# A change to a kernel

A Trainium2 kernel in raw Bass. Each change is traced through the code before it is run; then its result is given, and at the end why.

## The inputs

From the reference program:

~~~python
D_MODEL = 1024
BATCH = 1
SEQ = 1024
DEPTH = 1
HEAD_DIM = 64
N_ATT_HEADS = 6
N_KV_GROUPS = 2
ATT_WIDTH = N_ATT_HEADS * HEAD_DIM
KV_WIDTH = N_KV_GROUPS * HEAD_DIM
N_IDX_HEADS = 8
IDX_DIM = 32
TOPK_MAX = 256
Q_BLOCK = 128
CONV_CHANNELS = 384
SHORT_CONV_K = 3
N_CROSS_HEADS = 4
CROSS_WIDTH = N_CROSS_HEADS * HEAD_DIM
MEM_LEN = 256
N_BRANCHES = 3
D_FF = 2816
FFN_CONV_K = 3
ROPE_THETA = 500000.0
ROPE_FRACTION = 4
NORM_EPS = 1e-6
PROJ_SIZES = (ATT_WIDTH, KV_WIDTH, KV_WIDTH, N_IDX_HEADS * IDX_DIM, IDX_DIM, N_IDX_HEADS,
              3 * CONV_CHANNELS, CROSS_WIDTH, N_BRANCHES * D_MODEL)
PROJ_WIDTH = sum(PROJ_SIZES)
N_MIXERS = 2
N_MEM = 256
MEM_HEADS = 4
MEM_HD = 64
SB_HEADS = 12
SB_HD = 64
SB_BLOCK = 128
HG_HEADS = 6
HG_DK = 128
HG_DV = 128
HG_CHUNK = 64
D_FF_2 = 4 * D_MODEL
D_MIX = SB_HEADS * SB_HD + MEM_HEADS * MEM_HD
SB_PROJ = 3 * SB_HEADS * SB_HD + MEM_HEADS * MEM_HD
N_LAYERS_A = (DEPTH + N_MIXERS - 1) // N_MIXERS
LN_EPS = 1e-5
def setup_inputs(seed=0):
    out = dict(first_inputs(seed))
    for name, value in second_inputs(seed + 1).items():
        if name != "x":
            out[name + "_2"] = value
    return out
def setup_inputs(seed=0):
    import zlib
    import numpy as np
    out = dict(_drawn_inputs(seed))
    spreads = {}
    factors = {'b_gate': 8.0, 'g_mem': 8.0, 'g_ffn': 4.074, 'g_final': 2.702, 'ln_ffn_b_2': 2.782}
    for name, (base, spread) in spreads.items():
        noise = np.random.default_rng([zlib.crc32(name.encode()), seed]).standard_normal(out[name].shape)
        drawn = base * np.exp(spread * noise) if base else spread * noise
        out[name] = __import__('jax').numpy.asarray(drawn.astype(out[name].dtype))
    for name, factor in factors.items():
        out[name] = (out[name] * factor).astype(out[name].dtype)
    return out
~~~

## The kernel

This version passes the check below. Parts that the changes do not touch are left out, as marked.

~~~python
from contextlib import ExitStack
import numpy as np
import concourse.bass as bass
from concourse import mybir
F32 = mybir.dt.float32
F32R = mybir.dt.float32r
ACT = mybir.ActivationFunctionType
ALU = mybir.AluOpType
AX = mybir.AxisListType
P = 128
S = 1024
D = 1024
KB = D // P
TB = S // P
MEM = 256
# ... lines 16 to 24 left out
EPS_RMS, EPS_LN = 1e-6, 1e-5
ALPHA = 2.0 ** 0.25
SCALE = HD ** -0.5
# ... lines 28 to 78 left out
    first, last = DSA_X0[s - 2] - 1, DSA_X0[s - 1] - 2
    return first + (last - first) * j // (REP - 1)
LOGITS_AT = {}
for _n in range(REP * DSA_LEAD, REP * DSA_STEPS):
    LOGITS_AT.setdefault(logits_at(_n // REP, _n % REP), []).append(_n)
# ... lines 84 to 90 stand in the diff
    return [(r + a * half, r + (1 - a) * half, half) for r in range(0, rows, step) for a in range(2)]
HEAD_STEPS = 12
# ... lines 93 to 132 left out
def cols(h):
    return slice(0, S) if h is None else slice(512 * h, 512 * h + 512)
# ... lines 135 to 137 left out
def squares_before(norm, k=0, h=None):
    return sum(len(pieces(n)) for n in range(1, norm)) + (place(norm, k, h) if k else 0)
def added_before(norm, k=0, h=None):
    return (sum(1 <= p[0] < KB - 2 for n in range(1, norm) for p in pieces(n))
            + (sum(1 <= p[0] < KB - 2 for p in pieces(norm)[:place(norm, k, h)]) if k else 0))
def summed_before(norm, k=0, h=None):
    return added_before(norm, k, h) - added_before(3)
def halves_before(norm, k=0):
# ... lines 146 to 160 left out
def build(nc, io, out):
    with ExitStack() as ctx:
        base = (nc.sbuf_base + 31) // 32 * 32
        def at(name, shape, dtype, kib):
            return nc.alloc_sbuf_tensor_at(name, shape, dtype, offset=base + int(kib * 1024))
        def sem(name):
            return ctx.enter_context(nc.semaphore(name))
        def pair(name):
            return [sem(f"{name}{s}") for s in range(2)]
        raw = at("raw", [P, RAW, D], F32, 0)
        w_hi = at("w_hi", [P, 2, D], F32R, 8)
        w_lo = at("w_lo", [P, 2, D], F32R, 16)
        a_hi = at("a_hi", [P, KB, S], F32R, 24)
# ... lines 174 to 180 stand in the diff
        zero = at("zero", [P, 8], F32, 111.75)
        Y0 = 112
# ... lines 183 to 191 left out
        x_squares = at("x_squares", [P, KB, 512], F32, Y0 + 74)
        mem_squares = at("mem_squares", [P, KB, MEM], F32, Y0 + 90)
        m_hi = at("m_hi", [P, KB, MEM], F32R, Y0 + 74)
        m_lo = at("m_lo", [P, KB, MEM], F32R, Y0 + 82)
# ... lines 196 to 198 left out
        km_f = at("km_f", [P, 2, MEM], F32, Y0 + 94)
        vm_f = at("vm_f", [P, 2, MEM], F32, Y0 + 96)
        vm_t = at("vm_t", [P, 2, MEM], F32, Y0 + 90)
        m_in = at("m_in", [P, KB, MEM], F32, Y0 + 98)
# ... lines 203 to 216 left out
        x_res = at("x_res", [P, KB, S], F32, Y0)
# ... lines 218 to 241 left out
        t3_lo, t3_low_end = at("t3_lo", [P, 3, 512], F32R, Y0 + 32), at("t3_low_end", [P, 512], F32R, 105)
# ... lines 243 to 253 stand in the diff
        std, rstd = tiny[:, 32:40], tiny[:, 40:48]
        best = tiny[:, 48:96].rearrange("p (b e) -> p b e", e=8)
        taps_act, taps_dve = tiny[:, 96:96 + 6 * FG], tiny[:, 128:128 + 6 * FG]
        wi_f = tiny[:, 160:160 + TB * IDX_H].rearrange("p (i h) -> p i h", h=IDX_H)
        dense = ctx.enter_context(nc.psum_tensor("dense", [P, 2, S], F32))
        side = ctx.enter_context(nc.psum_tensor("side", [P, 2, S], F32))
# ... lines 260 to 264 left out
        x_loaded = [[sem(f"x_loaded{h}{c}") for c in range(4)] for h in range(2)]
# ... lines 266 to 279 stand in the diff
        y2_low = sem("y2_split_by_pool")
# ... lines 281 to 388 left out
        def _(sp):
            sp.dma_start(small[:, :], io["small"]).then_inc(consts_in, 16)
            for name in tuple(MATRICES)[:2]:
                sp.dma_start(mats[name][:, :], io[name]).then_inc(consts_in, 16)
# ... lines 393 to 398 left out
            for name in tuple(MATRICES)[2:]:
                sp.dma_start(mats[name][:, :], io[name]).then_inc(tables_in, 16)
# ... lines 401 to 410 left out
            for h in range(2):
                for k in range(KB):
                    sp.wait_ge(shifted, KB * (2 + h) + k + 1)
                    sp.dma_start(out[:, k, cols(h)], x_res[:, k, cols(h)]).then_inc(out_stored, 16)
# ... lines 415 to 417 left out
        def _(pool):
            def split(t, r, loads):
                pool.wait_ge(weights_loaded[r], loads)
                pool.tensor_tensor(w_hi[:, r % 2, :], raw[:, r, :], zero[:, 0:1].broadcast_to([P, D]), ALU.add).then_inc(weights_rounded, 1)
# ... lines 422 to 497 left out
            def pair_pieces(f):
# ... lines 499 to 507 left out
                pool.tensor_tensor(f_sum[:, :], w21, w22, ALU.add).then_inc(w_combined, 1)
# ... lines 509 to 546 left out
            def weight_pieces(i, c):
# ... lines 548 to 556 left out
                pool.tensor_tensor(w_sum, w21, w22, ALU.add).then_inc(w_combined, 1)
# ... lines 558 to 570 left out
            def weight_group(i):
# ... lines 572 to 584 left out
                for n in range(1, KB // 2):
# ... lines 586 to 589 left out
                    pool.tensor_tensor(w_hi[:, r, :], raw[:, r, :], zero[:, 0:1].broadcast_to([P, D]), ALU.add).then_inc(weights_rounded, 1)
# ... lines 591 to 598 left out
        def _(pe):
# ... lines 600 to 647 left out
            def first_two(t, u, ready, sums=None, spread=None, sums_at=2, spread_at=6, lag=4):
# ... lines 649 to 664 left out
                for m in range(2):
                    for b in range(KB):
                        if m == 0:
# ... lines 668 to 705 stand in the diff
                    pe.wait_ge(weights_split, t + m + 1)
# ... lines 707 to 712 left out
                half_product(t + 1, half_bank(norm, KB - 1, 1), a_hi, a_lo, 1, 0, KB, KB).then_inc(tile_done, 1)
# ... lines 714 to 724 stand in the diff
            for t in range(T_KI, T_MEM):
# ... lines 726 to 730 left out
                if t == 2:
# ... lines 732 to 736 left out
                    pe.wait_ge(mem_scaled, KB)
                    emptied(pe, T_KI)
                    for b in range(TB):
                        last = pe.matmul(side[:, 0, b * IDX_H:b * IDX_H + IDX_H], T[:, 0, b * P:b * P + P],
                                         small[:, SMALL["pick_wi"]:SMALL["pick_wi"] + IDX_H], start=True, stop=True,
                                         skip_group_check=True)
                    last.then_inc(wi_turned, 1)
            def memory_block(t, b):
# ... lines 745 to 748 left out
                last = product(t % 2, halves(dense, t % 2, MEM if own else S), m_hi if own else a_hi, m_lo if own else a_lo,
# ... lines 750 to 1064 left out
            def scores(n):
# ... lines 1066 to 1078 left out
                pe.matmul(z, qs_lo[:, s, q], ks[:, s, k], start=False, stop=True, skip_group_check=True).then_inc(z_ready, 1)
# ... lines 1080 to 1088 left out
            def values(u):
# ... lines 1090 to 1099 left out
                pe.matmul(o, sv[:, head % 3, kb, :], wt_lo[:, u % 2, c0:512], start=False, stop=group_end(u) is not None,
                          skip_group_check=True).then_inc(pv_done, 1)
# ... lines 1102 to 1226 left out
        def _(act):
            met_n = [0]
            def square(norm, k, h, u):
# ... lines 1230 to 1232 left out
                act.activation(T[:, k % 2 if k else 3, cols(h)], x_res[:, k, cols(h)], ACT.Square).then_inc(squares, 1)
            def round_first(t):
                act.wait_ge(tile_done, t - 1)
                act.wait_ge(weights_loaded[t % RAW], 16 * (t // RAW) + 16)
# ... lines 1237 to 1250 stand in the diff
            def normed_high(k, h):
                act.wait_ge(scaled, KB * (2 + h) + k + 1)
                act.activation(a_hi[:, k, cols(h)], normed(k, h), ACT.Copy).then_inc(parts["h2"][0], 1)
            def shift(norm, k, h, bias, which):
                act.wait_ge(scaled, KB * (2 * norm + h) + k + 1)
                act.activation(x_res[:, k, cols(h)], third(k)[:, cols(h)], ACT.Identity, bias=par(bias, k)).then_inc(shifted, 1)
                if which is not None:
                    act.drain()
                    act.activation(a_hi[:, k, cols(h)], x_res[:, k, cols(h)], ACT.Copy).then_inc(parts[which][0], 1)
            act.wait_ge(consts_in, CONSTS)
            def square_input(k, h):
                act.wait_ge(x_loaded[h][k // 2], 16)
                act.activation(x_squares[:, k, :] if h else T[:, k // 2, cols(k % 2)], x_in[:, k, cols(h)], ACT.Square
                               ).then_inc(x_squared, 1)
            for k in range(KB):
                square_input(k, 0)
# ... lines 1267 to 1279 stand in the diff
            for k in range(KB):
                act.activation(mem_squares[:, k, :], m_in[:, k, :], ACT.Square).then_inc(mem_squared, 1)
            def swap_rows(t):
                act.drain()
                for to, at_row, rows in swaps(t):
                    act.dma_start(T[to:to + rows, 3 - t % 2, :], T[at_row:at_row + rows, t % 2, :]).then_inc(swapped[t % 2], 16)
# ... lines 1286 to 1296 left out
            for t in range(T_KI, T_MEM):
# ... lines 1298 to 1300 left out
                act.activation(T[:, t % 2, :], dense[:, t % 2, :], ACT.Copy).then_inc(sums_free[t % 2], 1)
# ... lines 1302 to 1309 stand in the diff
                    swap_rows(t)
                if 2 <= t < T_K + 2:
                    stack_high(t - 2)
            def memory_copy(t, u, n, qc):
                act.wait_ge(tile_done, t + 1)
                dst, width = (km_f[:, n, :], MEM) if n < 2 else (vm_t[:, n - 2, :], MEM) if n < 4 else (qc[:, n - 4, :], S)
# ... lines 1316 to 1329 left out
            def second_exponentials(n):
# ... lines 1331 to 1333 left out
                for q in range(4):
                    e = 4 * (n % 2) + q
                    last = act.activation(T[:, n % 2, q * MEM:q * MEM + MEM], side[:, 0, q * MEM:q * MEM + MEM],
                                          ACT.Exp, bias=neg_max[:, e:e + 1], scale=SCALE,
                                          accum_out=row_sum[:, e:e + 1])
# ... lines 1339 to 1395 left out
            def round_queries(s):
# ... lines 1397 to 1399 left out
                act.activation(qq[group_rows(g), s % DSA_QUERIES, :, :], q_f[group_rows(g), :, i * P:i * P + P], ACT.Copy,
                               scale=-SCALE).then_inc(q_high, 1)
# ... lines 1402 to 1432 left out
            def exponentials(n):
                e = n % 8
                act.wait_ge(d_least, n + 1)
                act.activation(strip_of(n), strip_of(n), ACT.Exp, bias=row_least[:, e:e + 1], scale=-1.0,
                               accum_out=row_sum[:, e:e + 1]).then_inc(d_exp, 1)
# ... lines 1438 to 1466 left out
            for j in range(KB):
# ... lines 1468 to 1471 left out
                if j in (KB // 2 - 2, KB - 2):
                    half = slice(0, KB // 2) if j < KB // 2 else slice(KB // 2, KB)
                    act.dma_start(x_res[:, half, :], io["x_t"][:, half, :]).then_inc(x_back, 16)
            for k in range(KB - 2):
                square(1, k, None, T_WO)
# ... lines 1477 to 1483 stand in the diff
                if k == 3:
                    round_first(T_FF + 1)
                if k == 4:
# ... lines 1487 to 1493 stand in the diff
                for c in range(2):
# ... lines 1495 to 1498 left out
                    act.activation(T[:, slot, :], dense[:, t % 2, :], ACT.Copy, scale=tap(f, c, 0)).then_inc(tap_ready, 1)
# ... lines 1500 to 1534 left out
            def gate_tap(f, h):
# ... lines 1536 to 1538 left out
                act.activation(T[:, 2, cols(h)], T[:, 0, cols(h)], ACT.Copy, scale=tap(f, 0, 0)).then_inc(tap_ready, 1)
            def value_tap(f, h):
                act.wait_ge(product_ready, f)
                if h:
                    act.wait_ge(quad_taken, 3 * (f - FF_PLAIN) + 2)
                    act.activation(T[:, 3, cols(1)], T[:, 1, cols(1)], ACT.Copy, scale=tap(f, 1, 0)).then_inc(tap_ready, 1)
# ... lines 1545 to 1602 left out
            memory_copy(T_KV2, U_KV2, 0, None)
# ... lines 1604 to 1611 stand in the diff
            memory_copy(T_KV2 + 2, U_KV2 + 2, 2, None)
            for h in range(2):
                for k in range(KB):
                    high(2, k, h, x_res[:, k, :], "x2")
# ... lines 1616 to 1620 left out
            act.dma_start(spill_x, x_res[:, :, :]).then_inc(x_spilled, 16)
            def take_q(p, half, heads=range(2)):
# ... lines 1623 to 1627 left out
                for e in heads:
                    if 2 * p + e >= 3:
                        act.wait_ge(z_ready, HEAD_STEPS * (2 * p + e - 2))
                    for d in range(2):
                        last = act.activation(qs_hi[HD * d:HD * d + HD, (2 * p + e) % 3, x], src[HD * e:HD * e + HD, :], ACT.Copy,
                                              scale=SCALE)
# ... lines 1634 to 1666 left out
            for n in range(STICK_STEPS + PV_LAG + 1):
# ... lines 1668 to 1672 left out
                if n == STICK_STEPS:
                    act.dma_start(x_res[:, 0:2, :], spill_x[:, 0:2, :]).then_inc(x_returned[0], 16)
                    act.dma_start(x_res[:, 2:KB, :], spill_x[:, 2:KB, :]).then_inc(x_returned[1], 16)
# ... lines 1676 to 1710 left out
                square(3, k, None, U_OUT2)
# ... lines 1712 to 1718 stand in the diff
                if k == 3:
                    round_first(T_FF2 + 1)
                if k == 4:
# ... lines 1722 to 1728 stand in the diff
                for f in range(FG):
# ... lines 1730 to 1805 left out
            for k in range(KB // 2, KB):
# ... lines 1807 to 1813 stand in the diff
                if k == 2:
# ... lines 1815 to 1822 stand in the diff
            act.wait_ge(out_stored, 2 * KB * 16)
            meet(act, "act", met_n)
        @block.vector
        def _(dve):
            met_n = [0]
            def add_square(norm, k, h):
# ... lines 1829 to 1832 left out
                dve.tensor_tensor(T[:, 3, c], T[:, 3, c], T[:, k % 2, c], ALU.add).then_inc(added, 1)
            def add_residual(norm, k, h, u):
# ... lines 1835 to 1838 left out
                if k > 1:
# ... lines 1840 to 1866 stand in the diff
                dve.reciprocal(rstd[:, b], std[:, b]).then_inc(rstd_ready, 1)
            def scale_part(norm, k, h, src, dst, gain, used=None):
                c = cols(h)
                if k == 0:
                    dve.wait_ge(spread_ready, 2 * norm + h + 1)
                if used is not None and k >= 3:
                    dve.wait_ge(used, k - 2 + KB * h)
                dve.scalar_tensor_tensor(dst[:, c], src[:, c], par(gain, k), side[:, 0 if norm >= 3 else 1, c], ALU.mult, ALU.mult
                                         ).then_inc(scaled, 1)
            def low_part(k, h, src, which):
                c = cols(h)
# ... lines 1878 to 1884 stand in the diff
                if k >= 3:
                    dve.wait_ge(shifted, KB * (2 * (norm - 3) + h) + k - 2)
                scale_part(norm, k, h, x_res[:, k, :], third(k), gain)
# ... lines 1888 to 1890 left out
            def scale_input(k, h):
# ... lines 1892 to 1907 stand in the diff
                    low_part(k - 1, 1, x_in[:, k - 1, :], "h")
# ... lines 1909 to 1925 stand in the diff
                                         ).then_inc(mem_scaled, 1)
# ... lines 1927 to 1930 left out
            def rotate(t, dst, rows=P):
                tab, r, c, other = 0 if t < T_K else 2, slice(0, rows), t % 2, 3 - t % 2
                dve.wait_ge(swapped[c], 16 * sum(len(swaps(u)) for u in range(c, t + 1, 2)))
                dve.tensor_tensor(T[r, other, :], T[r, other, :], rope_tab[r, tab + 1, :], ALU.mult)
                dve.tensor_tensor(dst, T[r, c, :], rope_tab[r, tab, :], ALU.mult)
                dve.drain()
                return dve.tensor_tensor(dst, dst, T[r, other, :], ALU.add)
# ... lines 1938 to 1950 left out
            dve.tensor_copy(tiny[:, 160:160 + TB * IDX_H], side[:, 0, 0:TB * IDX_H])
# ... lines 1952 to 1960 left out
            for n in range(IDX_STEPS):
# ... lines 1962 to 1965 left out
                if h == 0:
                    dve.tensor_scalar(sc, T[:, n % 2, 0:w], wi_f[:, i, h:h + 1], None, ALU.mult).then_inc(rel_used, 1)
# ... lines 1968 to 1974 left out
                dve.tensor_tensor(score[:, e - P:e], score[:, e - P:e], mats["causal_q"][:, :],
                                  ALU.add if i >= TOPK // P else ALU.subtract)
# ... lines 1977 to 2005 left out
            def memory_max(n):
# ... lines 2007 to 2010 left out
                dve.tensor_scalar(neg_max[:, e:e + 4], row_max[:, e:e + 4], -SCALE, None, ALU.mult).then_inc(lg_max, 1)
# ... lines 2012 to 2086 left out
            def gate_blocks(i):
                for j in range(2):
# ... lines 2089 to 2095 left out
                    dve.tensor_tensor(g1, dense[:, (t + 3) % 2, :], g1, ALU.mult).then_inc(sums_free[(t + 3) % 2], 1)
                    dve.wait_ge(tile_done, i * 8 + (t + 4))
                    dve.tensor_tensor(g2, side[:, j, :], g2, ALU.mult).then_inc(branch_free[j], 1)
                    dve.drain()
                    dve.tensor_tensor(g1, g1, g2, ALU.add).then_inc(part_ready, 1)
# ... lines 2101 to 2103 left out
            def mask(n):
# ... lines 2105 to 2113 left out
                dve.tensor_tensor_reduce(out=strip_of(n), in0=side[:, n % 2, 0:P * (i + 1)], in1=sc, scale=1.0, scalar=-TAKEN,
                                         op0=ALU.add, op1=ALU.min, accum_out=row_least[:, e:e + 1]).then_inc(d_least, 1)
            def normalise(n):
# ... lines 2117 to 2120 left out
                dve.tensor_scalar(strip_of(n), strip_of(n), inv_sum[:, e:e + 1], None, ALU.mult).then_inc(d_probs, 1)
# ... lines 2122 to 2151 left out
            def evict_half(norm, k, h, u, add):
                c = cols(h)
                if h is None:
                    add(k, c, dense[:, u % 2, :]).then_inc(sums_free[u % 2], 1)
# ... lines 2156 to 2158 left out
                add(k, c, half_bank(norm, k, h)).then_inc(half_evicted if h == 0 else sums_free[u % 2], 1)
            def add_out(k, h):
# ... lines 2161 to 2164 left out
                evict_half(1, k, h, T_WO + k, lambda k, c, src: dve.tensor_tensor(x_res[:, k, c], x_res[:, k, c], src, ALU.add))
# ... lines 2166 to 2172 left out
            def scale_normed(k, h):
                if k == 0:
                    dve.wait_ge(spread_ready, 2 + h + 1)
                dve.scalar_tensor_tensor(normed(k, h), x_res[:, k, cols(h)], par("g_ffn", k), side[:, 1, cols(h)], ALU.mult, ALU.mult
                                         ).then_inc(scaled, 1)
            def normed_low(k, h):
# ... lines 2179 to 2185 stand in the diff
                scale_normed(k, 0)
                if k:
# ... lines 2188 to 2194 stand in the diff
                scale_normed(k, 1)
                if k:
                    normed_low(k - 1, 1)
            normed_low(KB - 1, 1)
            def down(i, t0, u0, per, n0, behind=None, scale=1.0, tiles=KB):
                for n in range(tiles):
# ... lines 2201 to 2205 left out
                    if scale == 1.0:
                        dve.tensor_tensor(x_res[:, n, :], x_res[:, n, :], dense[:, u % 2, :], ALU.add
                                          ).then_inc(sums_free[u % 2], 1)
                    else:
                        dve.scalar_tensor_tensor(x_res[:, n, :], x_res[:, n, :], scale, dense[:, u % 2, :], ALU.mult, ALU.add
# ... lines 2211 to 2224 left out
            def inner_product(f, g, v):
                dve.wait_ge(acted, f + 1)
                dve.tensor_tensor(g, g, v, ALU.mult).then_inc(product_ready, 1)
# ... lines 2228 to 2230 left out
            def take_down(g, n):
# ... lines 2232 to 2236 left out
                dve.tensor_tensor(x_res[:, n, :], x_res[:, n, :], dense[:, u % 2, :], ALU.add).then_inc(sums_free[u % 2], 1)
            def pair_heads(f):
# ... lines 2239 to 2242 left out
                dve.tensor_tensor(T[:, 0, 0:512], quad_bank(1), part_copies[:, 0, :], ALU.add).then_inc(quad_taken, 1)
# ... lines 2244 to 2250 left out
                dve.tensor_tensor(T[:, 1, 512:S], own, part_copies[:, 2, :], ALU.add).then_inc(quad_taken, 1)
                dve.wait_ge(piece_done, 6 * k + 6)
                dve.tensor_tensor(T[:, 0, 512:S], quad_bank(2), part_copies[:, 1, :], ALU.add).then_inc(quad_taken, 1)
# ... lines 2254 to 2325 left out
            for n in range(KB):
                take_down(DOWNS - 1, n)
# ... lines 2328 to 2335 stand in the diff
                    scale_part(2, k, h, x_res[:, k, :], x_res[:, k, :], "g_final")
                    if k:
                        low_part(k - 1, h, x_res[:, k - 1, :], "x2")
                low_part(KB - 1, h, x_res[:, KB - 1, :], "x2")
            def take_q(p, half, heads=range(2)):
                src, x = project_bank(p, 0, half), slice(512 * half, 512 * half + 512)
                dve.wait_ge(q_rounded, 2 * p + half + 1)
                for e in heads:
                    r, s = slice(HD * e, HD * e + HD), (2 * p + e) % 3
                    for d in range(2):
                        last = dve.scalar_tensor_tensor(qs_lo[HD * d:HD * d + HD, s, x], src[r, :], SCALE,
                                                        qs_hi[r, s, x].bitcast(F32), ALU.mult, ALU.subtract)
# ... lines 2348 to 2382 left out
            for n in range(STICK_STEPS + PV_LAG + 1):
                e = n - PV_LAG - 1
                if e >= 0 and group_end(e) is not None:
                    head, th = group_end(e) // 2, group_end(e) % 2
                    dve.wait_ge(low_ready, group_end(e) + 1)
                    dve.tensor_tensor(y2_f[HD * (head % 2):HD * (head % 2) + HD, head // 2, 512 * th:512 * th + 512],
                                      out_bank(th)[0:HD, :], out_low[:, th, :], ALU.add).then_inc(y_copied, 1)
                if n < STICK_STEPS:
# ... lines 2391 to 2395 left out
                    dve.tensor_tensor_scan(strip[:, 0:width][:, ::-1], strip[:, 0:width][:, ::-1],
                                           zero[:, 0:1].broadcast_to([P, width]), before[:, 0:1] if kind == 2 else 1.0,
                                           ALU.mult, ALU.add).then_inc(scanned, 1)
# ... lines 2399 to 2420 left out
            def add_mixed(k, h):
# ... lines 2422 to 2425 left out
                evict_half(3, k, h, U_OUT2 + k, lambda k, c, src: dve.scalar_tensor_tensor(
                    x_res[:, k, c], x_res[:, k, c], ALPHA, src, ALU.mult, ALU.add))
# ... lines 2428 to 2432 left out
                    add_square(3, k - 1, None)
# ... lines 2434 to 2440 stand in the diff
                centre(3, k, 0)
            add_mixed(KB - 2, 1)
            for k in range(KB):
# ... lines 2444 to 2446 left out
                if k:
# ... lines 2448 to 2454 stand in the diff
            centre(3, 1, 1)
            for k in range(KB):
# ... lines 2457 to 2459 left out
                if k:
                    low_part(k - 1, 1, x_res[:, k - 1, :], "x3")
            low_part(KB - 1, 1, x_res[:, KB - 1, :], "x3")
            quads = [x_res[:, 4 * n:4 * n + 4, cols(h)] for n in range(2) for h in range(2)]
# ... lines 2464 to 2491 left out
            def sevenths(i, behind=None):
                for c in range(2):
                    pair = c - 2 + SEVENTHS
                    dve.wait_ge(parts["hidden2"][1], i * 8 + (4 * c - 4))
                    for n, (f, half) in enumerate(QUADS):
# ... lines 2497 to 2505 left out
                        dve.scalar_tensor_tensor(place, place, 0.0, place, ALU.max, ALU.mult).then_inc(squared, 1)
# ... lines 2507 to 2511 left out
            def squared_relu(i):
                for f in range(FG):
# ... lines 2514 to 2519 left out
                    dve.tensor_tensor(T[:, f, :], dense[:, u % 2, :], T[:, f, :], ALU.mult).then_inc(squared, 1)
# ... lines 2521 to 2534 left out
            def add_down(k, h):
# ... lines 2536 to 2538 left out
                evict_half(4, k, h, U_LAST + k, lambda k, c, src: dve.tensor_tensor(x_res[:, k, c], x_res[:, k, c], src, ALU.add))
# ... lines 2540 to 2542 left out
            for k in range(KB // 2, KB):
                add_down(k, 0)
# ... lines 2545 to 2551 stand in the diff
            add_down(KB // 2 + 1, 1)
# ... lines 2553 to 2557 left out
            for k in range(KB):
                scale_centred(4, k, 0, "ln2_g")
                if k == 1:
                    add_down(KB - 1, 1)
# ... lines 2562 to 2568 stand in the diff
                centre(4, k, 1)
# ... lines 2570 to 2574 left out
def blocks_of(w, rows, cols):
    return np.stack([w[r][:, cols] for r in rows], axis=1)
def pack(x):
    tiles = np.zeros((TILES, P, KB, P), np.float32)
    n = [0]
    def put(*parts):
        at = 0
        for w, rows, cols in parts:
            b = blocks_of(w, rows, cols)
            tiles[n[0], :, at:at + b.shape[1], :b.shape[2]] = b
            at += b.shape[1]
# ... lines 2586 to 2588 left out
    full = rows(*range(KB))
    w = x["w_in"][0]
    off = np.cumsum([0, 384, 128, 128, 256, 32, 8, CONV, CONV, CONV, 256])
    o_q, o_k, o_v, o_qi, o_ki, _, o_bg, o_cg, o_u, o_qc, o_gate = off
    def cols(o, j=0):
        return slice(o + P * j, o + P * j + P)
# ... lines 2595 to 2620 left out
    for f in range(FB):
        assert n[0] == up_at(f)
        put((x["w_up"][0], full, cols(0, f)))
        put((x["w_up"][0], full, cols(FF, f)))
# ... lines 2625 to 2627 left out
    for j in range(4):
        put((x["w_mem_kv_2"][0], full, cols(0, j)))
    w = x["w_in_sb_2"][0]
    o_k, o_v, o_qc = SB_H * HD, 2 * SB_H * HD, 3 * SB_H * HD
    for j in range(2):
        put((w, full, cols(o_qc, j)))
    for j in range(SB_H // 2):
        for o in (0, o_k, o_v):
            put((w, full, cols(o, j)))
    for j in range(KB):
        put((x["w_out_2"][0], full, cols(0, j)))
    for f0 in range(0, FB2, FG):
        group = range(f0, f0 + FG)
        for f in group:
            put((x["w_up_2"][0], full, cols(0, f)))
        for j in range(0, KB, 2):
            put((x["w_down_2"][0], rows(*group), cols(0, j)), (x["w_down_2"][0], rows(*group), cols(0, j + 1)))
    assert n[0] == TILES
# ... lines 2646 to 2652 stand in the diff
    for n, half in ((0, 4), (2, 8)):
        freq = np.float32(500000.0) ** (-np.arange(half, dtype=np.float32) / np.float32(half))
        ang = np.arange(S, dtype=np.float32)[:, None] * freq.astype(np.float32)[None, :]
        d = r % (8 * half)
        on = d < 2 * half
        tab[:, n] = np.where(on[:, None], np.cos(ang).T[d % half], 1.0)
        tab[:, n + 1] = np.where(on[:, None], np.where(d < half, -1.0, 1.0)[:, None] * np.sin(ang).T[d % half], 0.0)
    c = {k: np.ascontiguousarray(v, np.float32) for k, v in c.items()}
    c["rope_tab"] = tab
    return c
def small_params(x):
    s = np.zeros((P, SMALL_N), np.float32)
    def put(name, a):
        s[:, SMALL[name]:SMALL[name] + a.shape[1]] = a
    def by_block(v):
        return v.reshape(-1, P).T
    for name, src in (("g_mix", "g_mix"), ("g_mem", "g_mem"), ("g_ffn", "g_ffn"), ("ln1_g", "ln_mix_g_2"),
                      ("ln1_b", "ln_mix_b_2"), ("ln2_g", "ln_ffn_g_2"), ("ln2_b", "ln_ffn_b_2")):
# ... lines 2671 to 2693 left out
~~~

## The check

Each version is built for the chip and then run in the instruction-level simulator with its race detector on. The run must end, and the outputs must be finite and agree with the reference within bounds. A version can fail by a data race, a semaphore race, a deadlock, NaN or inf, wrong values, a read of memory that it has not written, or a refusal by the build. The simulator fills memory that was never written with NaN and refuses most reads of bytes that still belong to an earlier tile.

## Change 1, to the kernel above

~~~diff
--- before.py
+++ after.py
@@ -84,7 +84,7 @@
 QUERIES_AT = {logits_at(s - 1, 0): s for s in range(DSA_QUERIES, DSA_STEPS)}
 IDX_S = S - TOPK
 STACK = 3 * IDX_D
-MATRICES = {"ident": 104, "ones": 104.5, "causal_q": 107, "strict_q": 107.5}
+MATRICES = {"ident": 104, "mean": 104.5, "causal_q": 107, "strict_q": 107.5}
 BEFORE_INDEX = 4
 def swaps(t):
     step, half, rows = (HD, HD // 8, P) if t >= T_K else (IDX_D, IDX_D // 8, IDX_D if t == T_KI else P)
@@ -174,7 +174,7 @@
         a_lo = at("a_lo", [P, KB, S], F32R, 56)
         T = at("T", [P, 4, S], F32, 88)
         mats = {name: at(name, [P, P], F32, kib) for name, kib in MATRICES.items()}
-        ident, ones = mats["ident"], mats["ones"]
+        ident, mean = mats["ident"], mats["mean"]
         small = at("small", [P, SMALL_N], F32, 109.5)
         tiny = at("tiny", [P, 256], F32, 110.75)
         bias_now = tiny[:, 224:225]
@@ -243,11 +243,15 @@
         t1, t2 = (at(f"t{n}", [P, 4, 512], F32, Y0 + kib) for n, kib in ((1, 78), (2, 94)))
         t3, t3_end, t4 = at("t3", [P, 3, 512], F32, Y0 + 32), at("t3_end", [P, 512], F32, 105), at("t4", [P, 4, S], F32, 56)
         QUADS = ((0, 0), (1, 1), (0, 1), (1, 0))
+        def own_squares(h):
+            return side[:, 0, 512 * h:512 * h + 4]
+        def own_means(h):
+            return side[:, 0, 512 * h + 4:512 * h + 8]
         def low_half(q):
             return slice(0, 512) if q % 2 == 0 else slice(512, 1024)
         def par(name, k=0):
             return small[:, SMALL[name] + k:SMALL[name] + k + 1]
-        own_sum, own_total, own_square = tiny[:, 232:240], tiny[:, 240:248], tiny[:, 248:256]
+        own_var, own_mean, own_square = tiny[:, 232:240], tiny[:, 240:248], tiny[:, 248:256]
         row_max, neg_max = tiny[:, 0:8], tiny[:, 8:16]
         row_least = neg_max
         row_sum, inv_sum = tiny[:, 16:24], tiny[:, 24:32]
@@ -266,14 +270,14 @@
         mem_loaded, mem2_loaded = sem("mem_loaded"), sem("mem2_loaded")
         met = {e: sem(f"met_{e}") for e in ("pe", "act", "dve")}
         squares, added, summed = sem("squares_ready"), sem("squares_added"), sem("residuals_summed")
-        x_squared, mem_squared, mem_sum, mem_own = sem("x_squared"), sem("mem_squared"), sem("mem_sum"), sem("mem_own_sums")
-        mem_std, mem_diag, mem_spread, mem_scaled = sem("mem_std"), sem("mem_diagonals"), sem("mem_spread"), sem("mem_scaled")
+        x_squared, x_paired, mem_squared, mem_sum = sem("x_squared"), sem("x_squares_paired"), sem("mem_squared"), sem("mem_sum")
+        mem_std, mem_rstd, mem_spread, mem_scaled = sem("mem_std"), sem("mem_inverse_std"), sem("mem_spread"), sem("mem_scaled")
         half_tile, half_evicted = sem("half_tile_done"), sem("half_tile_evicted")
         sum_ready, own_ready = sem("sum_ready"), sem("own_sums_ready")
         std_ready, rstd_ready = sem("std_ready"), sem("inverse_std_ready")
-        diag_ready, spread_ready = sem("diagonals_ready"), sem("spread_ready")
+        spread_ready = sem("spread_ready")
         scaled, shifted = sem("scaled_ready"), sem("shifted_ready")
-        centred, mean_ready = sem("centred_ready"), sem("mean_ready")
+        centred, mean_ready, mean_spread = sem("centred_ready"), sem("mean_ready"), sem("mean_spread")
         parts = {n: (sem(n + "_rounded"), sem(n + "_split")) for n in (
             "h", "mem", "ym", "yc", "ya", "merged", "h2", "hidden", "x2", "mem2", "y2", "x3", "hidden2")}
         yc_ready = sem("conv_out_ready")
@@ -668,38 +672,50 @@
                             pe.wait_ge(ready, KB + b + 1)
                         last = half_product(t + m, dense[:, (u + m) % 2, cols(1)], a_hi, a_lo, 1, b, b + 1, KB)
                     last.then_inc(tile_done, 1)
-            def sum_part(src, c, at, start, stop):
-                return pe.matmul(side[:, at, c], ones[:, :], src[:, c], start=start, stop=stop)
+            def mean_part(src, h, start, stop):
+                return pe.matmul(side[:, 1, cols(h)], mean[:, :], src[:, cols(h)], start=start, stop=stop)
+            def own_part(to, src, start, stop):
+                for n in range(to.shape[-1]):
+                    last = pe.matmul(to[:, n:n + 1], src[:, P * n:P * n + P], mean[:, 0:1], start=start and n == 0, stop=stop,
+                                     skip_group_check=True)
+                return last
+            def spread_columns(to, values):
+                for n in range(values.shape[-1]):
+                    last = pe.matmul(to[:, P * n:P * n + P], values[:, n:n + 1].broadcast_to([P, P]), ident[:, :], start=True,
+                                     stop=True, skip_group_check=True)
+                return last
             def spread(norm, h):
-                pe.wait_ge(diag_ready, 2 * norm + h + 1)
-                pe.matmul(side[:, 0 if norm >= 3 else 1, cols(h)], ones[:, :], T[:, 2, cols(h)], start=True, stop=True
-                          ).then_inc(spread_ready, 1)
+                pe.wait_ge(rstd_ready, 2 * norm + h + 1)
+                spread_columns(side[:, 0 if norm >= 3 else 1, cols(h)], rstd[:, 4 * h:4 * h + 4]).then_inc(spread_ready, 1)
             def first_sums(h):
-                for k in range(KB):
-                    pe.wait_ge(x_squared, KB * h + k + 1)
-                    src = x_squares[:, k, :] if h else T[:, k // 2, cols(k % 2)]
-                    last = pe.matmul(side[:, 0, cols(h)], ones[:, :], src, start=k == 0, stop=k == KB - 1)
+                terms = KB if h else KB // 2
+                for k in range(terms):
+                    pe.wait_ge(x_squared, KB * h + k + 1) if h else pe.wait_ge(x_paired, k + 1)
+                    last = own_part(own_squares(h), x_squares[:, k, :] if h else T[:, k, cols(0)], k == 0, k == terms - 1)
                 last.then_inc(sum_ready, 1)
             def square_sums(norm, h):
                 pe.wait_ge(added, added_before(norm, KB - 3, h) + 1)
-                sum_part(T[:, 3, :], cols(h), 0, True, False)
+                own_part(own_squares(h), T[:, 3, cols(h)], True, False)
                 for k in (KB - 2, KB - 1):
                     pe.wait_ge(squares, squares_before(norm, k, h) + 1)
-                    last = sum_part(T[:, k % 2, :], cols(h), 0, False, k == KB - 1)
+                    last = own_part(own_squares(h), T[:, k % 2, cols(h)], False, k == KB - 1)
                 last.then_inc(sum_ready, 1)
             def moments(norm, h, u):
                 pe.wait_ge(summed, summed_before(norm, KB - 3, h) + 1)
-                sum_part(T[:, 2, :], cols(h), 1, True, False)
+                mean_part(T[:, 2, :], h, True, False)
+                own_part(own_means(h), T[:, 2, cols(h)], True, False)
                 pe.wait_ge(added, added_before(norm, KB - 3, h) + 1)
-                sum_part(T[:, 3, :], cols(h), 0, True, False)
+                own_part(own_squares(h), T[:, 3, cols(h)], False, False)
                 out_evicted(pe, norm, u, KB - 2, h)
-                sum_part(x_res[:, KB - 2, :], cols(h), 1, False, False)
+                mean_part(x_res[:, KB - 2, :], h, False, False)
+                own_part(own_means(h), x_res[:, KB - 2, cols(h)], False, False)
                 pe.wait_ge(squares, squares_before(norm, KB - 2, h) + 1)
-                sum_part(T[:, (KB - 2) % 2, :], cols(h), 0, False, False)
+                own_part(own_squares(h), T[:, (KB - 2) % 2, cols(h)], False, False)
                 out_evicted(pe, norm, u, KB - 1, h)
-                sum_part(x_res[:, KB - 1, :], cols(h), 1, False, True).then_inc(mean_ready, 1)
+                own_part(own_means(h), x_res[:, KB - 1, cols(h)], False, True).then_inc(mean_ready, 1)
                 pe.wait_ge(squares, squares_before(norm, KB - 1, h) + 1)
-                sum_part(T[:, (KB - 1) % 2, :], cols(h), 0, False, True).then_inc(sum_ready, 1)
+                own_part(own_squares(h), T[:, (KB - 1) % 2, cols(h)], False, True).then_inc(sum_ready, 1)
+                mean_part(x_res[:, KB - 1, :], h, False, True).then_inc(mean_spread, 1)
             def last_two(norm, t, u, sums):
                 for m in range(2):
                     pe.wait_ge(sums_free[(u + m) % 2], (u + m) // 2)
@@ -714,11 +730,11 @@
             def memory_squares():
                 for k in range(KB):
                     pe.wait_ge(mem_squared, k + 1)
-                    last = pe.matmul(side[:, 0, 0:MEM], ones[:, :], mem_squares[:, k, :], start=k == 0, stop=k == KB - 1)
+                    last = own_part(side[:, 0, 0:2], mem_squares[:, k, :], k == 0, k == KB - 1)
                 last.then_inc(mem_sum, 1)
             def memory_spread():
-                pe.wait_ge(mem_diag, 1)
-                pe.matmul(side[:, 1, 0:MEM], ones[:, :], T[:, 2, 0:MEM], start=True, stop=True).then_inc(mem_spread, 1)
+                pe.wait_ge(mem_rstd, 1)
+                spread_columns(side[:, 1, 0:MEM], rstd[:, 0:2]).then_inc(mem_spread, 1)
             pe.wait_ge(consts_in, CONSTS)
             first_sums(0)
             spread(0, 0)
@@ -1237,14 +1253,11 @@
                 act.activation(w_hi[:, t % 2, :], raw[:, t % RAW, :], ACT.Copy).then_inc(weights_rounded, 1)
             def root(norm, h):
                 b, eps = slice(4 * h, 4 * h + 4), EPS_LN if norm >= 3 else EPS_RMS
-                act.wait_ge(own_ready, 2 * norm + h + 1)
-                act.activation(std[:, b], own_sum[:, b], ACT.Sqrt, bias=eps, scale=1.0 / D).then_inc(std_ready, 1)
-            def diagonal(norm, h):
-                act.wait_ge(rstd_ready, 2 * norm + h + 1)
-                for n in range(4):
-                    q, e = slice(512 * h + P * n, 512 * h + P * n + P), 4 * h + n
-                    last = act.activation(T[:, 2, q], ident[:, :], ACT.Copy, scale=rstd[:, e:e + 1])
-                last.then_inc(diag_ready, 1)
+                if norm >= 3:
+                    act.wait_ge(own_ready, 2 * (norm - 3) + h + 1)
+                else:
+                    act.wait_ge(sum_ready, 2 * norm + h + 1)
+                act.activation(std[:, b], own_var[:, b] if norm >= 3 else own_squares(h), ACT.Sqrt, bias=eps).then_inc(std_ready, 1)
             def high(norm, k, h, src, which):
                 act.wait_ge(scaled, KB * (2 * norm + h) + k + 1)
                 act.activation(a_hi[:, k, cols(h)], src[:, cols(h)], ACT.Copy).then_inc(parts[which][0], 1)
@@ -1267,13 +1280,11 @@
             for k in range(2):
                 square_input(k, 1)
             root(0, 0)
-            diagonal(0, 0)
             for k in range(KB):
                 if k < KB - 2:
                     square_input(k + 2, 1)
                 high(0, k, 0, x_in[:, k, :], "h")
             root(0, 1)
-            diagonal(0, 1)
             for k in range(KB):
                 high(0, k, 1, x_in[:, k, :], "h")
             act.wait_ge(mem_loaded, 16)
@@ -1302,8 +1313,8 @@
                 if t < T_V and t != 1:
                     swap_rows(t)
                 if t == 1:
-                    act.wait_ge(mem_own, 1)
-                    act.activation(std[:, 0:2], own_sum[:, 0:2], ACT.Sqrt, bias=EPS_RMS, scale=1.0 / D).then_inc(mem_std, 1)
+                    act.wait_ge(mem_sum, 1)
+                    act.activation(std[:, 0:2], side[:, 0, 0:2], ACT.Sqrt, bias=EPS_RMS).then_inc(mem_std, 1)
                     for k in range(KB):
                         act.wait_ge(mem_scaled, k + 1)
                         act.activation(m_hi[:, k, :], m_in[:, k, :], ACT.Copy).then_inc(parts["mem"][0], 1)
@@ -1477,7 +1488,6 @@
             square(1, KB - 2, 0, T_WO)
             square(1, KB - 1, 0, T_WO)
             root(1, 0)
-            diagonal(1, 0)
             round_first(T_FF)
             square(1, KB - 2, 1, T_WO)
             for k in range(KB):
@@ -1487,7 +1497,6 @@
                     square(1, KB - 1, 1, T_WO)
                 normed_high(k, 0)
             root(1, 1)
-            diagonal(1, 1)
             for k in range(KB):
                 normed_high(k, 1)
             def plain_gated(f):
@@ -1604,8 +1613,6 @@
             round_weights(2)
             root(2, 0)
             root(2, 1)
-            for h in range(2):
-                diagonal(2, h)
             act.preload_act_table_set("exp_and_others")
             memory_copy(T_KV2 + 1, U_KV2 + 1, 1, None)
             round_weights(3)
@@ -1712,7 +1719,6 @@
             square(3, KB - 2, 0, U_OUT2)
             square(3, KB - 1, 0, U_OUT2)
             root(3, 0)
-            diagonal(3, 0)
             round_first(T_FF2)
             square(3, KB - 2, 1, U_OUT2)
             for k in range(KB):
@@ -1722,7 +1728,6 @@
                     square(3, KB - 1, 1, U_OUT2)
                 shift(3, k, 0, "ln1_b", "x3")
             root(3, 1)
-            diagonal(3, 1)
             for k in range(KB):
                 shift(3, k, 1, "ln1_b", "x3")
             def squared_relu(i):
@@ -1807,7 +1812,6 @@
                 square(4, k, 0, U_LAST)
             square(4, KB // 2, 1, U_LAST)
             root(4, 0)
-            diagonal(4, 0)
             square(4, KB // 2 + 1, 1, U_LAST)
             square(4, KB // 2 + 2, 1, U_LAST)
             for k in range(KB):
@@ -1815,8 +1819,6 @@
                     square(4, KB - 1, 1, U_LAST)
                 if k == 4:
                     root(4, 1)
-                if k == 5:
-                    diagonal(4, 1)
                 shift(4, k, 0, "ln2_b", None)
             for k in range(KB):
                 shift(4, k, 1, "ln2_b", None)
@@ -1840,27 +1842,17 @@
                     dve.wait_ge(summed, summed_before(norm, k, h))
                 dve.tensor_tensor(T[:, 2, c], x_res[:, 0, c] if k == 1 else T[:, 2, c], x_res[:, k, c], ALU.add
                                   ).then_inc(summed, 1)
-            def own_sums(norm, h):
+            def own_variance(norm, h):
                 b = slice(4 * h, 4 * h + 4)
-                def diagonals(at, total):
-                    for n in range(4):
-                        q, e = slice(512 * h + P * n, 512 * h + P * n + P), 4 * h + n
-                        last = dve.tensor_tensor_reduce(out=T[:, 2, q], in0=side[:, at, q], in1=ident[:, :], scale=1.0,
-                                                        scalar=0.0, op0=ALU.mult, op1=ALU.add, accum_out=total[:, e:e + 1])
-                    return last
-                if norm >= 3:
-                    dve.wait_ge(mean_ready, 2 * (norm - 3) + h + 1)
-                    diagonals(1, own_total)
-                    dve.drain()
-                    dve.scalar_tensor_tensor(own_square[:, b], own_total[:, b], 1.0 / D, own_total[:, b], ALU.mult, ALU.mult)
+                dve.wait_ge(mean_ready, 2 * (norm - 3) + h + 1)
+                dve.tensor_copy(own_mean[:, b], own_means(h))
+                dve.drain()
+                dve.tensor_tensor(own_square[:, b], own_means(h), own_mean[:, b], ALU.mult)
+                dve.drain()
                 dve.wait_ge(sum_ready, 2 * norm + h + 1)
-                last = diagonals(0, own_sum)
-                if norm >= 3:
-                    dve.drain()
-                    dve.tensor_tensor(own_sum[:, b], own_sum[:, b], own_square[:, b], ALU.subtract)
-                    dve.drain()
-                    last = dve.tensor_scalar(own_sum[:, b], own_sum[:, b], 0.0, None, ALU.max)
-                last.then_inc(own_ready, 1)
+                dve.tensor_tensor(own_var[:, b], own_squares(h), own_square[:, b], ALU.subtract)
+                dve.drain()
+                dve.tensor_scalar(own_var[:, b], own_var[:, b], 0.0, None, ALU.max).then_inc(own_ready, 1)
             def inverse_roots(norm, h):
                 b = slice(4 * h, 4 * h + 4)
                 dve.wait_ge(std_ready, 2 * norm + h + 1)
@@ -1878,7 +1870,9 @@
                 low((a_hi[:, k, c], a_lo[:, k, c]), k, src[:, c], which, KB * h + k + 1)
             def centre(norm, k, h):
                 c = cols(h)
-                dve.scalar_tensor_tensor(x_res[:, k, c], side[:, 1, c], -1.0 / D, x_res[:, k, c], ALU.mult, ALU.add
+                if k == 0:
+                    dve.wait_ge(mean_spread, 2 * (norm - 3) + h + 1)
+                dve.scalar_tensor_tensor(x_res[:, k, c], side[:, 1, c], -1.0, x_res[:, k, c], ALU.mult, ALU.add
                                          ).then_inc(centred, 1)
             def scale_centred(norm, k, h, gain):
                 dve.wait_ge(centred, KB * (2 * (norm - 3) + h) + k + 1)
@@ -1892,16 +1886,17 @@
                 dve.wait_ge(x_loaded[h][k // 2], 16)
                 scale_part(0, k, h, x_in[:, k, :], x_in[:, k, :], "g_mix")
             dve.wait_ge(consts_in, CONSTS)
-            own_sums(0, 0)
+            for k in range(KB // 2):
+                dve.wait_ge(x_squared, 2 * k + 2)
+                dve.tensor_tensor(T[:, k, cols(0)], T[:, k, cols(0)], T[:, k, cols(1)], ALU.add).then_inc(x_paired, 1)
             inverse_roots(0, 0)
             for k in range(KB):
                 scale_input(k, 0)
                 if k:
                     low_part(k - 1, 0, x_in[:, k - 1, :], "h")
                 if k == 5:
-                    own_sums(0, 1)
+                    inverse_roots(0, 1)
             low_part(KB - 1, 0, x_in[:, KB - 1, :], "h")
-            inverse_roots(0, 1)
             for k in range(KB):
                 scale_input(k, 1)
                 if k:
@@ -1909,17 +1904,8 @@
             low_part(KB - 1, 1, x_in[:, KB - 1, :], "h")
             dve.wait_ge(mem_loaded, 16)
             dve.wait_ge(mem_sum, 1)
-            for n in range(2):
-                q = slice(P * n, P * n + P)
-                last = dve.tensor_tensor_reduce(out=T[:, 2, q], in0=side[:, 0, q], in1=ident[:, :], scale=1.0, scalar=0.0,
-                                                op0=ALU.mult, op1=ALU.add, accum_out=own_sum[:, n:n + 1])
-            last.then_inc(mem_own, 1)
             dve.wait_ge(mem_std, 1)
-            dve.reciprocal(rstd[:, 0:2], std[:, 0:2])
-            dve.drain()
-            for n in range(2):
-                last = dve.tensor_scalar(T[:, 2, P * n:P * n + P], ident[:, :], rstd[:, n:n + 1], None, ALU.mult)
-            last.then_inc(mem_diag, 1)
+            dve.reciprocal(rstd[:, 0:2], std[:, 0:2]).then_inc(mem_rstd, 1)
             dve.wait_ge(mem_spread, 1)
             for k in range(KB):
                 dve.scalar_tensor_tensor(m_in[:, k, :], m_in[:, k, :], par("g_mem", k), side[:, 1, 0:MEM], ALU.mult, ALU.mult
@@ -2179,7 +2165,6 @@
                 dve.wait_ge(parts["h2"][0], KB * h + k + 1)
                 dve.tensor_tensor(a_lo[:, k, cols(h)], normed(k, h), a_hi[:, k, cols(h)].bitcast(F32), ALU.subtract
                                   ).then_inc(parts["h2"][1], 1)
-            own_sums(1, 0)
             inverse_roots(1, 0)
             add_out(KB - 2, 1)
             for k in range(KB):
@@ -2188,7 +2173,6 @@
                     normed_low(k - 1, 0)
                 if k == 3:
                     add_out(KB - 1, 1)
-            own_sums(1, 1)
             normed_low(KB - 1, 0)
             inverse_roots(1, 1)
             for k in range(KB):
@@ -2328,8 +2312,6 @@
                 if 1 < n < KB - 1:
                     add_square(2, n - 1, None)
             for h in range(2):
-                own_sums(2, h)
-            for h in range(2):
                 inverse_roots(2, h)
             for h in range(2):
                 for k in range(KB):
@@ -2434,7 +2416,7 @@
             add_mixed(KB - 2, 0)
             add_square(3, KB - 3, None)
             add_mixed(KB - 1, 0)
-            own_sums(3, 0)
+            own_variance(3, 0)
             centre(3, 0, 0)
             inverse_roots(3, 0)
             for k in range(1, 6):
@@ -2448,7 +2430,7 @@
                     low_part(k - 1, 0, x_res[:, k - 1, :], "x3")
                 if k == 3:
                     add_mixed(KB - 1, 1)
-            own_sums(3, 1)
+            own_variance(3, 1)
             low_part(KB - 1, 0, x_res[:, KB - 1, :], "x3")
             inverse_roots(3, 1)
             centre(3, 0, 1)
@@ -2545,7 +2527,7 @@
                 if k < KB - 1:
                     add_square(4, k - 1, 0 if k > KB // 2 else None)
             add_down(KB // 2, 1)
-            own_sums(4, 0)
+            own_variance(4, 0)
             centre(4, 0, 0)
             inverse_roots(4, 0)
             centre(4, 1, 0)
@@ -2562,7 +2544,7 @@
                 if k < 3:
                     centre(4, k + 5, 0)
                 if k == 3:
-                    own_sums(4, 1)
+                    own_variance(4, 1)
                 if k == 4:
                     inverse_roots(4, 1)
             for k in range(6):
@@ -2646,7 +2628,7 @@
     return tiles.reshape(TILES, P, D)
 def constants():
     r = np.arange(P)
-    c = {"ident": np.eye(P), "ones": np.ones((P, P))}
+    c = {"ident": np.eye(P), "mean": np.full((P, P), 1.0 / D)}
     c["causal_q"] = np.where(r[None, :] <= r[:, None], 0.0, NEG)
     c["strict_q"] = np.where(r[None, :] < r[:, None], 0.0, NEG)
     tab = np.zeros((P, 4, S), np.float32)
~~~

### Trace

1. The hunks in order.
- `MATRICES` and the `mats` line rename `ones` to `mean`; `constants()` fills it with 1/D.
- New views: `own_squares(h)` is `side[:, 0, 512h:512h+4]`, `own_means(h)` is `side[:, 0, 512h+4:512h+8]`. `own_var` and `own_mean` take over the `tiny` columns of `own_sum` and `own_total`.
- Semaphores: `mem_own`, `mem_diag` and `diag_ready` go; `x_paired`, `mem_rstd` and `mean_spread` arrive.
- PE: `sum_part` becomes `mean_part` and `own_part`. `spread`, `first_sums`, `square_sums`, `moments`, `memory_squares` and `memory_spread` change.
- ACT: `root` reads PSUM directly for norms below 3; every `diagonal` goes; the memory root waits on `mem_sum`.
- DVE: `own_sums` becomes `own_variance`, for norms 3 and 4 only; `centre` waits on `mean_spread`; squares of x are paired; the memory diagonals go.

2. Name check. Does `mean` arrive? The load loop goes over `tuple(MATRICES)[:2]`, which is `ident`, `mean`, through `io[name]`. `constants()` has both keys. The io binding itself is left out. Both are covered by `consts_in`, for which PE waits before `first_sums(0)`.

3. Arithmetic of `own_part`. For n=0, lhsT is `src[:, 0:128]` and rhs `mean[:, 0:1]`, so the output is [128,1] with out[m] = sum over k of src[k,m]/1024. Over eight blocks this is the mean per token, token m on partition m. The root's old `scale=1.0 / D` is gone accordingly. `centre` uses -1.0 instead of -1/D, and `own_square` is mean times mean. The scales agree.

4. `has_written` bits. Does starting only at n=0 lose a column? In `first_sums(0)`, k=0: n=0 starts and clears the bank's bits on all four quadrants. Columns 1, 2 and 3 have start False on clear bits and overwrite. At k=1 every bit is set and all four add; k=3 is the last. In `moments`, `own_part(own_means(h), T[:, 2, ...], True, False)` clears the bank, then `own_part(own_squares(h), T[:, 3, ...], False, False)` finds columns 0..3 clear and overwrites. No later start touches this bank before the sums end. This follows the Trainium skill's PSUM rule for two groups in a bank: `first_mm` on the first matmul only, with disjoint columns. `mean_part` lives in `side[:, 1]`, another bank.

5. `spread_columns`: lhsT is `values[:, n:n+1].broadcast_to([P, P])`, rhs `ident`. The output [m, j] is v[j], the token's value on every partition. Four starts in one bank clear bits, not data, and nothing accumulates. For norm 3 it writes the bank of `own_squares(h)`, after `rstd_ready`, which follows `own_ready`, which follows the DVE's reads. That is ordered.

6. x squares. DVE at k=0 waits `x_squared` 2, and squares 0 and 1 lie in `T[:, 0, cols(0)]` and `cols(1)`. The sum lands in `T[:, 0, cols(0)]`. At k=3 it waits 8 and uses T[:, 3]. PE waits `x_paired` k+1, up to 4, and reads `T[:, k, cols(0)]`. Half 1 waits 8+k+1, up to 16, and reads `x_squares`. The counts agree, and no cycle appears: `root(0, 0)` waits `sum_ready` 1, and before it ACT has issued ten squares, which need loads only.

7. Next writer of what ACT reads. `root(0, 0)` reads `side[:, 0, 0:4]`; `first_sums(1)` writes from column 512, a different bank. `memory_squares` returns to column 0 after `mem_squared`, which ACT increments later in its own FIFO, and also after `spread(0, 0)`, whose wait passes through `std_ready`. The `wi` matmuls wait `mem_scaled`, behind `mem_rstd` and `mem_std`. The reads are finished each time.

8. Memory root. `std[:, 0:2]` is rewritten after `mem_sum`, which PE posts after `spread(0, 0)` has waited for the DVE's reciprocal. `rstd[:, 0:2]` is rewritten after DVE waited `spread_ready`. `mem_rstd` rises once, and `memory_spread` waits 1. Fine.

9. Counts of `own_ready`: norm 3 wants 1 and 2, norm 4 wants 3 and 4; `own_variance` gives (3,0), (3,1), (4,0), (4,1). `mean_spread` likewise: `2 * (norm - 3) + h + 1`, posted once per `moments`. PE posts it after `sum_ready`, needing nothing from the DVE beyond evictions already made. No deadlock.

10. Legality: `tensor_tensor(own_square, own_means(h), own_mean)` has one PSUM input, and so has the subtract for `own_var`. DVE drains separate the dependent writes. The PSUM reads are fp32.

11. Now the bank in `moments`. PE issues `own_part(own_means(h), x_res[:, KB - 1, cols(h)], False, True).then_inc(mean_ready, 1)`. It then waits `squares` and issues `own_part(own_squares(h), T[:, (KB - 1) % 2, cols(h)], False, True).then_inc(sum_ready, 1)`. For h=0 the first group is columns 4..7 of `side[:, 0]`, bytes 16..31, and the second is columns 0..3, bytes 0..15: one 2 KiB bank, all four quadrants.

12. What does DVE do meanwhile? For norm 3, h=0: `dve.wait_ge(mean_ready, 1)`, then `dve.tensor_copy(own_mean[:, b], own_means(h))`, a drain, and `dve.tensor_tensor(own_square[:, b], own_means(h), ...)`. Only after these comes `dve.wait_ge(sum_ready, ...)`. Does anything hold PE's last four square matmuls until these two reads end? PE's only wait there is on `squares`, incremented by ACT in `square(3, KB - 1, 0, U_OUT2)`, which precedes anything that needs the variance. Nothing from the DVE after `mean_ready` stands between them.

13. The old code read means with `diagonals(1, own_total)` from `side[:, 1]`, while the squares went to `side[:, 0]`, so two banks kept them apart. The change puts both in one. The Trainium skill's PSUM page says a TensorE write and a VectorE read of one bank and quadrant collide even at disjoint columns, and must be guarded by bank. The bytes do not overlap, so a byte-level detector would be silent; a bank-level one reports it. The same shape recurs for (3,1), (4,0) and (4,1).

14. Is it close in time? `x_res` of block 7 releases both PE's mean matmuls and ACT's square. Both take a few hundred nanoseconds, so the squares wait is likely met near the moment the DVE starts its tiny reads.

15. `centre` reading `side[:, 1, c]`: at k=0 it waits `mean_spread`, after PE's last write there. Clean.

16. Weighing: arithmetic, bits, counts and lifetimes close. The remaining fault is the unordered same-bank pair of PE's final square sums and the DVE's reads of `own_means(h)`, first met in norm 3, half 0. The forecast is a PSUM bank conflict. The doubt is whether the check sees banks rather than bytes.

Verdict before the run: it fails with a data race (chance of passing: 32 in 100).

### Result

The version deadlocked.

~~~text
DeadlockException: Deadlock detected!
simulate(): machine quiescent with 58 timeline(s) still parked — deadlock:
  core 0 I-14349: parked on SemWait { wait: SyncWait { sync_type: semaphore, id: 143, ant_name: Some("scaled_ready"), wait_mode: sem_ge_imm, wait_value: Some(7), wait_reg: None }, receive_overhead_ns: 8 }
  core 0 I-18375: parked on SemWait { wait: SyncWait { sync_type: semaphore, id: 140, ant_name: Some("std_ready"), wait_mode: sem_ge_imm, wait_value: Some(2), wait_reg: None }, receive_overhead_ns: 7 }
[cut]
~~~

## Trying a fix

The message is cut, but both printed lines fit one cycle. The wait for `scaled_ready` 7 is ACT's in `high(0, 6, 0)`: `KB * 0 + 6 + 1`. The wait for `std_ready` 2 is the DVE's in `inverse_roots(0, 1)`: `2 * 0 + 1 + 1`. The change put that call at `k == 5` of the DVE's half-0 loop, in place of `own_sums(0, 1)`, when only six `scale_input(k, 0)` have run. The second `std_ready` comes from `root(0, 1)`, which ACT issues after all eight `high(0, k, 0)`. Each engine waits for the other. The repair lets the DVE finish half 0 first, so `inverse_roots(0, 1)` returns behind `low_part(KB - 1, 0, ...)`. ACT's order needs no edit. The printed orders for norms 1, 3 and 4 close no such cycle.

~~~diff
--- before.py
+++ after.py
@@ -1895,7 +1895,6 @@
                 if k:
                     low_part(k - 1, 0, x_in[:, k - 1, :], "h")
-                if k == 5:
-                    inverse_roots(0, 1)
             low_part(KB - 1, 0, x_in[:, KB - 1, :], "h")
+            inverse_roots(0, 1)
             for k in range(KB):
                 scale_input(k, 1)
~~~

The DVE now posts `scaled` 7 and 8 and finishes half 0's low parts before it waits for `std_ready` 2, so ACT reaches `root(0, 1)`. No count or space changes. The run now gets past norm 0 and may meet what the deadlock hid: in norms 3 and 4 the DVE reads `own_means(h)` while PE may still write `own_squares(h)` in the same bank. The bytes are disjoint; a detector that goes by bank would still refuse it. Chance of passing: 66 in 100.

The patched version failed with a data race.

~~~text
PsumBankConflict: PSUM bank conflict (core 0): DVE READ(side) and the earlier PE WRITE(side) both use PSUM bank 4, partitions 0-31, and nothing orders them: the earlier instruction is PE instruction #9441 and engine DVE is only synchronized with PE instructions through #9437. Two engines may not access one 2048-byte PSUM bank within the same 32-partition quadrant at the same time, reads included and whether or not their bytes overlap (here partitions 0-127 on PE and 0-127 on DVE): the bank is one single-ported RAM per partition and the hardware does not arbitrate. On trn2 the NEFF runs to completion and NRT reports TRAINIUM_NC_ERROR_TYPE_PSUM_COLLISION (NRT_EXEC_COMPLETED_WITH_ERR, code 1004), a colliding read can return corrupted data and a colliding Activation or DVE write is mostly dropped; measured for every pairing of a PE write, an Activation read or write and a DVE read or write in one block, clean across quadrants and across banks. Order the two with a semaphore wait, or put them on different banks. (neuron-cc's scheduler fences such pairs, in a pass concourse does not run; T
~~~

### A second try, on top of the first

The norm 0 deadlock is gone; the bank fault found by steps 11 to 13 now shows. The READ side of the message is the DVE in `own_variance`, reading `own_means(h)`; the WRITE side is PE instruction 9441 in bank 4. Behind the two tiles' four `dense` banks, bank 4 would be `side[:, 0, 0:512]`, so h is 0. DVE is synchronised through 9437 only, and 9441 - 9437 = 4 matches the four matmuls of the last `own_part(own_squares(h), ...)` behind the `mean_ready` increment. The change set this off by putting the means into the squares' bank. The repair holds both DVE reads of `own_means(h)` until those matmuls end, which `sum_ready` marks. Its wait moves ahead of the reads, in the function that serves both halves of norms 3 and 4, and no bank is needed.

~~~diff
--- before.py
+++ after.py
@@ -1846,9 +1846,9 @@
                 b = slice(4 * h, 4 * h + 4)
                 dve.wait_ge(mean_ready, 2 * (norm - 3) + h + 1)
+                dve.wait_ge(sum_ready, 2 * norm + h + 1)
                 dve.tensor_copy(own_mean[:, b], own_means(h))
                 dve.drain()
                 dve.tensor_tensor(own_square[:, b], own_means(h), own_mean[:, b], ALU.mult)
                 dve.drain()
-                dve.wait_ge(sum_ready, 2 * norm + h + 1)
                 dve.tensor_tensor(own_var[:, b], own_squares(h), own_square[:, b], ALU.subtract)
                 dve.drain()
~~~

All three PSUM reads of `own_variance` now follow PE's last square matmul of that half, and the next printed write to the bank, `spread`, waits behind `own_ready`. No deadlock can come of it: the same wait stood later in the same function, with only DVE work between. Counts and space stay. The remaining risk is a fault in norm 3 or 4 that the conflict hid, such as a left-out line that writes a `side` bank. Chance of passing: 86 in 100.

The patched version passed the check.

The pass confirms both patches together: the second run had passed the norm 0 deadlock, and the last one reports no bank conflict; no run tested the second hunk alone, and the patched version was not run on a chip. It cures the faults. It gives up the early place of `inverse_roots(0, 1)` and the overlap of the mean reads with PE's last square sums. The `mean_ready` wait is now redundant, since PE posts `sum_ready` later in its own order.

## Why change 1 failed

An in-order queue holds everything behind a wait, so the work that another engine needs before it posts has to stand ahead of that wait. The rule comes from the code plus the strict FIFO queues of ScalarE and VectorE, which the Trainium skill's page "PSUM — Partial Sum Buffer" gives. Before the change, the k=5 slot held `own_sums(0, 1)`, whose only wait was for PE, and `inverse_roots(0, 1)` came after the loop. A chip would hang too (not run).

The second fault has the PSUM page's rule, which step 13 gives: order by bank and quadrant, not by bytes. Separate banks for means and squares had protected the early mean reads.

The trace in hindsight. No step visited DVE's `scale_input(k, 0)` loop. Step 1 lists its hunk only as "squares of x are paired" and omits that `own_sums(0, 1)` became `inverse_roots(0, 1)`. Step 6 says "no cycle appears" after checking only `root(0, 0)`; the half 1 root was never checked. Step 9's "No deadlock" rests on norms 3 and 4 only. Everything needed to find the cycle stood in printed lines.

Steps 11 to 13 hold: once the deadlock was mended, the check reported that pair. This also settles step 16's doubt, since the check sees banks rather than bytes. The patched version has `own_variance` wait for `sum_ready` before its first read. Step 16 erred in taking the later fault for the first one without clearing the earlier path.

To carry over. When a block inside a loop is replaced by one that waits on a different engine, count what that engine needs from this queue before it posts, at exactly that trip, against what this queue has posted so far.
